# A change to a kernel

A Trainium2 kernel in Tile. Each change is traced through the code before it is run; then its result is given, and at the end why.

## The inputs

From the reference program:

~~~python
D_MODEL = 1024
BATCH = 1
SEQ = 128
DEPTH = 2
DEC_BATCH = 1
DEC_SEQ = 1024
PAST_LEN = 128
GRID_W = 64
D_MIX = D_MODEL
N_DIR = 2
RW_HEADS = 4
RW_HEAD = 64
RW_W = RW_HEADS * RW_HEAD
RW_DECAY_RANK = 64
RW_A_RANK = 64
RW_GATE_RANK = 128
RW_GN_EPS = 64e-5
RW_IN = 3 * RW_W + N_DIR * RW_DECAY_RANK + N_DIR * RW_A_RANK + RW_GATE_RANK
MLA_HEADS = 8
MLA_NOPE = 64
MLA_ROPE = 32
MLA_V = 64
MLA_Q_RANK = 256
MLA_KV_RANK = 128
MLA_W = MLA_HEADS * MLA_V
MLA_SCALE = (MLA_NOPE + MLA_ROPE) ** -0.5
ROPE_BASE = 10000.0
ROPE_AXIS_PAIRS = MLA_ROPE // 4
Q_BLOCK = 128
GM_GROUPS = 4
GM_GROUP_W = 64
GM_W = GM_GROUPS * GM_GROUP_W
CHUNK = 128
N_IN = RW_IN + MLA_Q_RANK + MLA_KV_RANK + MLA_ROPE + 2 * GM_W
D_FF = -(-8 * D_MODEL // (3 * 256)) * 256
ALPHA = (2 * DEPTH) ** 0.25
BETA = (8 * DEPTH) ** -0.25
F32 = jnp.float32
kernel_name = 'hybrid_rwkv7_mla_gmlp_diffusion_step'
~~~

The reference program's inputs, by name, type and shape:

~~~text
x_prompt: float32 [1, 128, 1024]
x_sample: float32 [1, 1024, 1024]
cache_ckv: float32 [1, 2, 128, 128]
cache_krope: float32 [1, 2, 128, 32]
state_rwkv: float32 [1, 2, 2, 4, 64, 64]
c: float32 [1, 1024]
c_ctx: float32 [1024]
ada_w: float32 [2, 1024, 6144]
ada_b: float32 [2, 6144]
w_in: float32 [2, 1024, 2080]
rw_conv: float32 [2, 3, 1152]
rw_w0: float32 [2, 2, 256]
rw_w2: float32 [2, 2, 64, 256]
rw_a0: float32 [2, 2, 256]
rw_a2: float32 [2, 2, 64, 256]
rw_g2: float32 [2, 128, 256]
rw_kk: float32 [2, 256]
rw_ka: float32 [2, 256]
rw_rk: float32 [2, 4, 64]
rw_gn_g: float32 [2, 256]
rw_gn_b: float32 [2, 256]
mla_q_norm: float32 [2, 256]
mla_q_up: float32 [2, 256, 768]
mla_kv_norm: float32 [2, 128]
mla_kv_up: float32 [2, 128, 1024]
gm_norm_g: float32 [2, 256]
gm_norm_b: float32 [2, 256]
gm_ws: float32 [2, 4, 128, 128]
gm_bs: float32 [2, 4, 128]
w_out: float32 [2, 1024, 1024]
ln1_g: float32 [2, 1024]
ln1_b: float32 [2, 1024]
ffn_w_in: float32 [2, 1024, 5632]
ffn_w_out: float32 [2, 2816, 1024]
ln2_g: float32 [2, 1024]
ln2_b: float32 [2, 1024]
~~~

## The kernel

This version passes the check below. Parts that the changes do not touch are left out, as marked.

~~~python
import math
from contextlib import ExitStack
import numpy as np
import concourse.bass as bass
import concourse.tile as tile
from concourse import mybir
F32 = mybir.dt.float32
F32R = mybir.dt.float32r
AF = mybir.ActivationFunctionType
ALU = mybir.AluOpType
AX = mybir.AxisListType
PSUM = bass.MemoryType.PSUM
DRAM = bass.MemoryType.DRAM
D = 1024
KD = D // 128
DEPTH = 2
T_LAT, T_CTX = 1024, 128
T = T_LAT + T_CTX
NT = T // 128
# ... lines 20 to 23 left out
D_FF = 2816
NF = D_FF // 128
ALPHA = (2 * DEPTH) ** 0.25
# ... lines 27 to 32 stand in the diff
_o = 0
for _n, _r in VECS:
    VOFF[_n] = _o
    _o += _r
NVEC = _o
COFF = {"ident": 0, "mask": 128, "q1": 256, "q2": 320, "bones": 384, "sel2": 512}
# ... lines 39 to 42 left out
def host_constants():
# ... lines 44 to 55 left out
    tok = np.arange(T_LAT)
# ... lines 57 to 63 left out
    rk = np.concatenate([cos, sin], 1).reshape(NT, 128, 32).transpose(1, 0, 2)
    return {"k_consts": out, "k_ropeq": np.ascontiguousarray(rq), "k_ropek": np.ascontiguousarray(rk)}
class Net:
    def __init__(self, ctx, tc, I, O, depth=DEPTH, dbg=None):
        self.ctx, self.tc, self.nc, self.I, self.O, self.depth, self.dbg = ctx, tc, tc.nc, I, O, depth, dbg
        self.uid = 0
        self.order = (0, 1, 2)
        self.flip = 0
    def pool(self, name, side=None, space=None, bufs=1):
# ... lines 73 to 75 left out
        if space is not None:
            kw["space"] = space
        st = ExitStack()
        p = st.enter_context(self.tc.tile_pool(**kw))
        return p, st.close
    def t(self, pool, shape, tag, dt=F32, bufs=None):
        self.uid += 1
        kw = dict(tag=tag, name=f"{tag}_{self.uid}")
        if bufs:
            kw["bufs"] = bufs
        return pool.tile(shape, dt, **kw)
    def psum(self, stream="ps"):
        b = self.banks[stream]
        b.append(b.pop(0))
        return self.t(self.ps, [128, 512], f"b{b[-1]}")
    def streams(self, **banks):
        self.banks = {k: [int(b) for b in x] for k, x in banks.items()}
    def mm3(self, out, terms):
        n = len(terms)
        mm = self.nc.tensor.matmul
        for i, (ah, al, bh, bl) in enumerate(terms):
            mm(out, ah, bh, start=(i == 0), stop=False)
            mm(out, ah, bl, start=False, stop=False)
            mm(out, al, bh, start=False, stop=(i == n - 1))
    def split(self, hi, lo, src, lo_eng=None):
        self.nc.scalar.copy(hi, src)
        (lo_eng or self.nc.vector).tensor_tensor(lo, src, hi.bitcast(F32), op=ALU.subtract)
    def copy(self, out, in_):
        self.flip ^= 1
        if self.flip:
            self.nc.scalar.copy(out, in_)
        else:
            self.nc.vector.tensor_copy(out, in_)
    def rsqrt(self, out, in_, n):
        self.nc.gpsimd.tensor_tensor(out, in_, self.mhalf[:, 0:n], op=ALU.pow)
    def dump(self, name, ap):
        if self.dbg is not None and name in self.O:
            self.nc.sync.dma_start(self.O[name], ap)
    def setup(self):
        nc = self.nc
        self.const, c0 = self.pool("const")
        self.ps, c1 = self.pool("ps", space=PSUM)
        self.streams(ps="0123", bg="67", mp="45")
        self.dram, c2 = self.pool("dram", space=DRAM)
        for c in (c0, c1, c2):
            self.ctx.callback(c)
# ... lines 122 to 124 left out
        self.ident, self.mask, self.q1, self.q2, self.bones = c("ident", 128), c("mask", 128), c("q1", 64), c("q2", 64), c("bones", 128)
# ... lines 126 to 129 left out
        d = lambda shape, tag, dt=F32: self.t(self.dram, shape, tag, dt)
        self.yd = d([128, 8, T], "yd")
        self.zA = d([NT, 128, 416], "zA")
        self.zd = d([128, 9, T], "zd")
# ... lines 134 to 139 left out
        self.rkd = d([128, 4, T], "rkd")
    def conditions(self, tmp):
        nc = self.nc
        cr = self.t(tmp, [16, 128], "cr")
# ... lines 144 to 146 left out
        nc.tensor.transpose(p[:, 0:16], cr, self.ident[0:16, 0:16])
# ... lines 148 to 150 left out
    def fill(self, tmp):
        nc = self.nc
        o = self.t(tmp, [128, T], "kk", bufs=2)[:, 0:520]
        nc.vector.memset(o, 0.0)
        self.xbd = [self.t(self.dram, [2, 2, 8, 4160], f"xbd{k}") for k in range(4)]
        for x in self.xbd:
# ... lines 157 to 159 left out
    def load_vecs(self, l, pool):
        nc = self.nc
        rows = self.t(pool, [NVEC, 128], "vrows")
        for i, (n, r) in enumerate(VECS):
            a = self.I[n][l]
            while len(a.shape) > 1:
                a = a.rearrange("a b c -> (a b c)") if len(a.shape) == 3 else a.rearrange("a b -> (a b)")
            nc.gpsimd.dma_start(rows[VOFF[n]:VOFF[n] + r], a.rearrange("(r p) -> r p", p=128))
# ... lines 168 to 172 left out
    def v(self, l, name, i=0, n=1):
        o = VOFF[name] + i
        return self.vec[l][:, o:o + n]
# ... lines 176 to 227 left out
    def to_h(self, i, rows, h, cols, tmp, bufs=2, halves=(0, 4), eng=None, act=False):
# ... lines 229 to 254 left out
    def split_w(self, r, a, tiles=None, eng=None, parts=1):
# ... lines 256 to 274 left out
    def project_a(self, l, tmp, ada=None, rows=None):
# ... lines 276 to 296 left out
        for g in groups:
            ps = {b: [self.psum("mp" if b == 1 and j and rows else "ps")[:, 0:416] for j in range(3)] for b in g}
# ... lines 299 to 315 left out
    def project_cols(self, l, tmp, tmp2):
        nc = self.nc
        where = [ZR[0], ZR[1], ZK[0], ZK[1], ZV[0], ZV[1], None, None, ZG]
        rows = (slice(0, 64), slice(64, 128))
# ... lines 320 to 323 left out
        hv = self.t(tmp2, [128, 8], "rhv")
# ... lines 325 to 444 left out
    def gated_mlp(self, l, tmp, gwT, gbs, gng):
# ... lines 446 to 476 left out
        def gu(i, p):
# ... lines 478 to 488 left out
    def mla_prep(self, l):
# ... lines 490 to 507 left out
        for i in range(NT):
# ... lines 509 to 515 left out
            nc.vector.tensor_scalar(ss[:, 0:1], ss[:, 0:1], 1.0 / 256, 1e-6, op0=ALU.mult, op1=ALU.add)
            nc.vector.tensor_scalar(ss[:, 1:2], ss[:, 1:2], 1.0 / 128, 1e-6, op0=ALU.mult, op1=ALU.add)
# ... lines 518 to 528 left out
            co = ropek[:, i, 0:16].rearrange("p (o c) -> p o c", o=1).to_broadcast([128, 2, 16])
            si = ropek[:, i, 16:32].rearrange("p (o c) -> p o c", o=1).to_broadcast([128, 2, 16])
# ... lines 531 to 534 left out
            nc.gpsimd.tensor_tensor(kr[:, 0, 16:32], kr[:, 0, 16:32], kr[:, 1, 0:16], op=ALU.add)
            p = self.psum("mp")
            for k in range(3):
                nc.tensor.transpose(p[:, 128 * k:128 * k + 128], zt[:, 128 * k:128 * k + 128], self.ident)
            nc.tensor.transpose(p[0:32, 384:512], kr[:, 0, :], self.ident)
# ... lines 540 to 545 left out
        nc.tensor.transpose(p[:, 0:128], cc[:, 0:128], self.ident)
        nc.tensor.transpose(p[0:32, 128:256], cc[:, 128:160], self.ident)
# ... lines 548 to 563 left out
        for pr in range(4):
            w = slice(128 * pr, 128 * pr + 128)
            for c0, n in ((0, 512), (512, 512), (1024, 256)):
                p = self.psum("mp")
                s = slice(c0, c0 + n)
                self.mm3(p[:, 0:n], [(kvh[:, 0, w], kvl[:, 0, w], ckh[:, s], ckl[:, s])])
# ... lines 570 to 573 left out
        for g0 in range(0, 10, 2):
            o = self.t(kp, [128, 2, 512], "ko", F32R, bufs=3).bitcast(F32)
            for g in range(2):
                p = self.psum("mp")
                s = slice(128 * (g0 + g), 128 * (g0 + g) + 128)
                self.mm3(p, [(ckh[:, s], ckl[:, s], kvh[:, 1], kvl[:, 1])])
                self.copy(o[:, g], p)
# ... lines 581 to 585 left out
        wr = [self.t(kp, [128, 2, 2, 8, 32], f"wr{x}", F32R) for x in "hl"]
        for k in range(2):
# ... lines 588 to 593 left out
            for x in range(2):
                a = wr[x][:, k].bitcast(F32)
                nc.scalar.mul(wr[x][:, k, 1, :, 0:16], a[:, 0, :, 16:32], -1.0)
                nc.scalar.copy(wr[x][:, k, 1, :, 16:32], a[:, 0, :, 0:16])
        for b in range(NB):
# ... lines 599 to 601 left out
            def up(w, x0, x1):
                p = self.psum("mp")
                self.mm3(p[:, 0:BLK], [(w[0][:, k][x0].rearrange(x1), w[1][:, k][x0].rearrange(x1), zqh[:, k, bs], zql[:, k, bs]) for k in range(2)])
# ... lines 605 to 611 left out
            for hg in range(2):
                pc = up(wr, (slice(None), 0, slice(4 * hg, 4 * hg + 4)), "p h n -> p (h n)")
# ... lines 614 to 616 left out
                nc.vector.tensor_tensor(f, pc[:, 0:BLK], cosin[:, 0], op=ALU.mult)
                nc.vector.tensor_tensor(g, pn[:, 0:BLK], cosin[:, 1], op=ALU.mult)
                nc.gpsimd.tensor_tensor(f, f, g, op=ALU.add)
# ... lines 620 to 625 left out
    def mla(self, l, ap):
        nc = self.nc
        def load(h, q0, kT):
            lat = q0 < T_LAT
            nq = 512 if lat else 128
            nt = nq // 128
            x_ = "" if lat else "c"
            t = q_tiles[x_].pop(0)
            q_tiles[x_].append(t)
            nc.gpsimd.memset(t[96:97, 0].bitcast(F32), 0.0)
            nc.sync.dma_start(t[0:96].bitcast(F32), self.qd[h, :, :, q0:q0 + nq])
            qT = t[:, 0], t[:, 1]
            mx = self.t(ap, [128, 4, 3], "mx" + x_, bufs=3)
            m = 128 if lat else 132
            def score(p, i, k0, n):
                nc.tensor.matmul(p[:, 0:n], qT[0][:, 128 * i:128 * i + 128], kT[0][:, k0:k0 + n], start=True, stop=True)
# ... lines 642 to 644 left out
                nc.vector.tensor_reduce(mx[:, i, c:c + 1], p, axis=AX.X, op=ALU.max)
            def narrow():
                p = self.psum("as")
# ... lines 648 to 686 stand in the diff
            def normalise():
                p = self.psum("as")
# ... lines 689 to 695 stand in the diff
                    nc.scalar.dma_start(self.yd[c, 2 + h // 2, q0 + w * i:q0 + w * i + w], o[64 * i:64 * i + 64, 0:w])
            return normalise
        def head(h):
            vt = self.t(ap, [128, 10, 64], "vt", bufs=2)
            nc.sync.dma_start(vt, self.vd[:, :, 64 * h:64 * h + 64].rearrange("g p n -> p g n"))
            kT = k_tiles[h % 2]
            nc.sync.dma_start(kT[0:64].bitcast(F32), self.kd[h])
            return (kT[:, 0], kT[:, 1]), vt
        eye = self.t(ap, [128, 133], "eye", F32R)
        nc.vector.tensor_copy(eye[:, 0:128], self.ident)
        ones = self.t(ap, [128, 64], "ones")
        nc.vector.memset(ones, 1.0)
        q_tiles = {x: [self.t(ap, [NQR, 2, nq], f"qT{x}{i}", F32R) for i in range(n)] for x, nq, n in (("", 512, 3), ("c", 128, 2))}
        k_tiles = [self.t(ap, [NQR, 2, NK], f"kT{i}", F32R) for i in range(2)]
        for t in [*k_tiles, *q_tiles[""], *q_tiles["c"]]:
            nc.gpsimd.memset(t[96:128].bitcast(F32), 0.0)
        for t in k_tiles:
            nc.vector.memset(t[96:97, 0].bitcast(F32), 1.0)
# ... lines 714 to 720 stand in the diff
            h, qs = units[n]
            if h not in heads:
                heads[h] = head(h)
            blocks.append([(q0, *load(h, q0, heads[h][0])) for q0 in qs])
            return [f for b in blocks[n] for f in b[2]]
# ... lines 726 to 742 stand in the diff
        nc.gpsimd.dma_start(g2, self.I["rw_g2"][l])
        hv = self.t(rp, [128, 4], "rhv")
        nc.vector.tensor_scalar(hv[:, 0:2], self.v(l, "rw_ka", 0, 2), -1.0, None, op0=ALU.mult)
        nc.vector.tensor_scalar(hv[:, 2:4], self.v(l, "rw_ka", 0, 2), -1.0, 1.0, op0=ALU.mult, op1=ALU.add)
        brk = self.t(rp, [128, 2, 128], "brk")
        for ct in range(2):
            nc.vector.tensor_scalar(brk[:, ct], self.bones, self.v(l, "rw_rk", ct), None, op0=ALU.mult)
        Q = self.t(rp, [128, 8, 64], "Q")
        nc.gpsimd.memset(Q, 0.0)
# ... lines 752 to 754 left out
        p = self.psum("rc")
        for ct in range(2):
            for d in range(2):
                nc.tensor.transpose(p[:, 64 * (2 * ct + d):64 * (2 * ct + d) + 64], sl[:, d, 2 * ct:2 * ct + 2].rearrange("p a b -> p (a b)"), self.ident[0:64, 0:64])
        S_lat = self.t(rp, [128, 2, 2, 64], "S", bufs=3)
        nc.vector.tensor_copy(S_lat.rearrange("p c u v -> p (c u v)"), p[:, 0:256])
# ... lines 761 to 786 stand in the diff
                    for ct in range(2):
                        nc.tensor.transpose(p[0:64, 128 * (2 * d + ct):128 * (2 * d + ct) + 128], state[True][:, ct, d, :], self.ident)
                so = self.t(rp, [64, 512], "so")
                nc.vector.tensor_copy(so, p[0:64])
                nc.scalar.dma_start(self.O["o_state"][0, l].rearrange("d h v k -> v (d h) k"), so.rearrange("p (a k) -> p a k", k=64))
# ... lines 792 to 801 stand in the diff
        n = 128
        rows = (slice(0, 64), slice(64, 128))
        ch = lambda a: a.rearrange("p c (j t) -> p c j t", t=C)
        cc = lambda a: a.rearrange("p (j c) t -> p c j t", j=2)
# ... lines 806 to 813 stand in the diff
            rev = (lambda a: a) if d == 0 else (lambda a: a[..., ::-1])
            z = self.t(rp, [128, 6, 128], "zin", bufs=2)
            nc.sync.dma_start(z, self.zd[:, 0:6, tn])
            sz = self.t(rp, [128, 4, 128], "szin", bufs=2)
            nc.sync.dma_start(sz, self.sd[:, d, :, fn])
            for h in range(2):
                nc.sync.dma_start(UV[rows[h], h, d], self.vtd[d, h, :, fn.start // C:fn.start // C + 2].rearrange("p j c v -> p (j c) v"))
# ... lines 821 to 824 left out
            nc.scalar.activation(cc(pb[:, :, 1:]), ch(cu), AF.Exp, scale=-LAM)
            nc.gpsimd.tensor_copy(EP[:, d], pb[:, :, C])
            ip = self.t(rp, [128, 2, 128], "pr_i")
            nc.scalar.activation(ip, cu, AF.Exp, scale=LAM)
            kd = self.t(rp, [128, 2, 128], "pr_k")
            for ct in range(2):
                nc.scalar.activation(kd[:, ct], ta[:, ct], AF.Identity, scale=hv[:, ct:ct + 1], bias=hv[:, 2 + ct:3 + ct])
            nc.vector.tensor_tensor(kd, kd, k, op=ALU.mult)
            ar = self.t(rp, [128, 4, 128], f"AR{d}", bufs=4)
            bk = self.t(rp, [128, 4, 192], f"BK{d}")
            AR[d], BK[d] = ar, bk
# ... lines 836 to 839 left out
            nc.gpsimd.tensor_tensor(ta, ta, kk, op=ALU.mult)
            nc.vector.tensor_tensor(cc(bk[:, :, 64:128]), ch(ta), ch(ip), op=ALU.mult)
# ... lines 842 to 863 stand in the diff
        diag = lambda a: a.rearrange("g j (b r) -> (g j b) r", b=4)[:, 0:1024].rearrange("q (s t) -> q s t", t=64)[:, :, 0:16]
        full = lambda a: a[:, 0:4096].rearrange("j (s t) -> s j t", t=64)
        ltd = self.t(self.dram, [2, 8, 4160], "ltd", bufs=2)
        for g in range(2):
            nc.sync.dma_start(full(ltd[g]), M1[rows[g], 1 - g, :, :, 0:64].rearrange("p c u t -> p (c u) t"))
        Db = self.t(rp, [64, 16, 16], "Db", bufs=2)
        nc.sync.dma_start(Db, diag(ltd))
        Xb = self.t(rp, [64, 2, 16, 16], "Xb")
        X = Xb[:, 0]
        nc.gpsimd.memset(X, 0.0)
        nc.gpsimd.memset(X.rearrange("p a b -> p (a b)")[:, 0:256:17], 1.0)
        nc.vector.tensor_copy(X[:, 1, 0:1], Db[:, 0, 1:2])
        for t_ in range(2, 16):
            pr = self.t(rp, [64, 240], "pr_x", bufs=2)
            pp = pr[:, 0:t_ * t_].rearrange("p (j s) -> p j s", s=t_)
            Lr = Db[:, 0:t_, t_].rearrange("p (o s) -> p o s", o=1).to_broadcast([64, t_, t_])
# ... lines 880 to 886 stand in the diff
            for g in range(2):
                nc.sync.dma_start(xz[rows[g], x], full(xd[x, g]))
        return xz
    def rw_double(self, rp, M1, xz, Q):
        nc = self.nc
        rows = (slice(0, 64), slice(64, 128))
        L = lambda j, rg, g, c: M1[rg, 1 - g, j // 2, j % 2, c]
# ... lines 894 to 926 stand in the diff
        p4 = lambda p: p[:, 0:256].rearrange("p (c u t) -> p c u t", c=2, u=2)
        for j in range(2):
            S = state[is_ctx]
            p = p4(self.psum("rc"))
            for g, ct, u, rg in gu:
                h, ro, cj = 1 - g, oth[g], 2 * j + ct
                nc.tensor.matmul(p[rg, ct, u], M1[ro, h, cj, u, 0:64], UV[ro, h, u, cj, :], start=True, stop=(S is None))
                if S is not None:
# ... lines 935 to 955 stand in the diff
                tmp = self.t(rp, [128, 2, 2, 64], "St")
                nc.vector.tensor_tensor(tmp, ps_, S, op=ALU.add)
                nc.vector.tensor_tensor(Sn, tmp, pc, op=ALU.mult)
            else:
                nc.vector.tensor_tensor(Sn, ps_, pc, op=ALU.mult)
            state[is_ctx] = Sn
            tf = t0 + C * j
            tb = T - f0 - C * j - C
            yf, yb = (Y[:, a // 128, :, a % 128:a % 128 + C] for a in (tf, tb))
            if (tf < 512) if not is_ctx else (j == 0):
                nc.scalar.copy(yf, po[:, :, 0])
                nc.scalar.copy(yb, po[:, :, 1, ::-1])
# ... lines 968 to 1020 stand in the diff
        for x, n in enumerate("gb"):
            nc.gpsimd.dma_start(gb[:, x], self.I[f"{name}_{n}"][l:l + 1].to_broadcast([128, D]))
        if factor is not None:
            nc.gpsimd.tensor_scalar(gb, gb, factor, None, op0=ALU.mult)
        return gb
    def normalise(self, z, tmp, pieces=1):
        nc = self.nc
        st = self.t(tmp, [128, 2, 6], "lst", bufs=3)
        for h in range(2):
            nc.vector.bn_stats(st[:, h], z[:, 512 * h:512 * h + 512])
        mv = self.t(tmp, [128, 2], "lmv", bufs=3)
        nc.vector.bn_aggr(mv, st)
        rs = self.t(tmp, [128, 2], "lrs", bufs=3)
        nc.vector.tensor_scalar(rs[:, 0:1], mv[:, 1:2], 1e-5, None, op0=ALU.add)
        self.rsqrt(rs[:, 0:1], rs[:, 0:1], 1)
        nc.vector.scalar_tensor_tensor(rs[:, 1:2], mv[:, 0:1], -1.0, rs[:, 0:1], op0=ALU.mult, op1=ALU.mult)
        for n in range(pieces):
            w = slice(D * n // pieces, D * (n + 1) // pieces)
            nc.scalar.activation(z[:, w], z[:, w], AF.Identity, scale=rs[:, 0:1], bias=rs[:, 1:2])
    def load_y(self, l, y, k, ring, a=0, e=T):
        r = self.raw(e - a, ring)
        self.nc.scalar.dma_start(r, self.yd[:, k, a:e])
# ... lines 1043 to 1047 left out
    def w_out(self, l, lnp, y, ws, gate, cols, wp):
# ... lines 1049 to 1055 left out
        def product(i, ns):
            if i == 8:
                gates.append(self.gate(l, 0, 1, lnp))
# ... lines 1059 to 1062 left out
            for n in ns:
# ... lines 1064 to 1066 left out
                self.mm3(p[:, 0:256], [(hh[:, k, s], hl[:, k, s], wh[:, k], wl[:, k]) for k in (6, 7, 0, 1, 2, 3, 4, 5)])
                nc.vector.tensor_tensor(zs[i][:, w], p[:, 0:256], gates[-1][:, w], op=ALU.mult)
        def finish(i):
            if i % 3 == 0:
                self.h2[i // 3] = self.hy()
            z = zs[i]
            x = self.t(lnp, [128, D], "xres")
            if l == 0:
                nc.scalar.dma_start(x, self.x_tile(i))
                nc.vector.scalar_tensor_tensor(z, x, ALPHA, z, op0=ALU.mult, op1=ALU.add)
            else:
                nc.scalar.dma_start(x, self.x[i])
                nc.vector.tensor_tensor(x, x, gp[:, 0], op=ALU.mult)
                nc.vector.tensor_tensor(x, x, gp[:, 1], op=ALU.add)
                nc.vector.tensor_tensor(z, z, x, op=ALU.add)
            self.normalise(z, lnp)
            self.to_h(i, z, self.h2[i // 3], cols, lnp, eng=nc.vector, act=True)
            (nc.vector if i > 6 else nc.gpsimd).tensor_tensor(z, z, gb[:, 0], op=ALU.mult)
            (nc.vector if i > 6 else nc.gpsimd).tensor_tensor(z, z, gb[:, 1], op=ALU.add)
            nc.scalar.dma_start(x1[i], z)
# ... lines 1087 to 1089 left out
        for i in range(NT):
            product(i, [3] if i < 3 else range(4))
            finish(i)
# ... lines 1093 to 1100 left out
    def ffn(self, l, lnp, extra, first):
        nc = self.nc
        accp, close_acc = self.pool("acc", "right")
        acc = [self.t(accp, [128, D], "acc", bufs=NT) for _ in range(NT)]
        fp, close = self.pool("ff", "right")
# ... lines 1106 to 1116 left out
        def part_in(f, b):
# ... lines 1118 to 1121 left out
            self.mm3(g[:, 0:BLK], [(wh[:, k, 0:128], wl[:, k, 0:128], hh[:, k], hl[:, k]) for k in range(KD)])
            self.mm3(u[:, 0:BLK], [(wh[:, k, 128:256], wl[:, k, 128:256], hh[:, k], hl[:, k]) for k in range(KD)])
# ... lines 1124 to 1127 left out
        def part_out(f):
            wh, wl = chunk_out(f)
            for i in range(NT):
                s = slice(128 * i, 128 * i + 128)
                for h in range(2):
                    w = slice(512 * h, 512 * h + 512)
                    p = self.psum()
                    self.mm3(p, [(hid[f + e][0][:, s], hid[f + e][1][:, s], wh[:, e, w], wl[:, e, w]) for e in range(2)])
                    if f == 0:
                        self.copy(acc[i][:, w], p)
                    else:
                        nc.vector.tensor_tensor(acc[i][:, w], acc[i][:, w], p, op=ALU.add)
            del hid[f], hid[f + 1]
        def before_last():
            for i in (8, *range(8)):
                if i in (8, 0):
                    gate = self.gate(l, 1, i // 8, lnp)
                nc.gpsimd.tensor_tensor(acc[i], acc[i], gate, op=ALU.mult)
                x = self.t(lnp, [128, D], "xres")
                nc.scalar.dma_start(x, self.x[i])
                nc.vector.scalar_tensor_tensor(acc[i], x, ALPHA, acc[i], op0=ALU.mult, op1=ALU.add)
            return gate
        for f in range(0, NF, 2):
            if f == 0:
                chunk_in(0)
                chunk_in(1)
                for f_ in range(2):
                    for b in self.order:
                        part_in(f_, b)
            else:
                chunk_in(f)
                for b in self.order:
# ... lines 1160 to 1165 left out
                for b in self.order:
# ... lines 1167 to 1169 left out
        last = l == self.depth - 1
        if last:
# ... lines 1172 to 1174 left out
        x2 = None if last else self.t(self.dram, [NT, 128, D], "x2")
        self.h = []
        for i in range(NT):
            if i == 8:
                gate = self.gate(l, 1, 1, lnp)
            z = acc[i]
            s = slice(128 * i, 128 * i + 128)
            for h in range(2):
                w = slice(512 * h, 512 * h + 512)
                p = self.psum()
                self.mm3(p, [(hid[NF - 4 + 2 * a + e][0][:, s], hid[NF - 4 + 2 * a + e][1][:, s], ws[a][0][:, e, w], ws[a][1][:, e, w]) for a in range(2) for e in range(2)])
                g = self.t(fp, [128, 512], "fs", bufs=2)
                nc.vector.tensor_tensor(g, p, gate[:, w], op=ALU.mult)
                (nc.vector if last and i > 6 else nc.gpsimd).tensor_tensor(z[:, w], z[:, w], g, op=ALU.add)
            if last:
                pieces = 4 if i == NT - 1 else 1
                self.normalise(z, lnp, pieces)
                for n in range(pieces):
                    w = slice(D * n // pieces, D * (n + 1) // pieces)
                    (nc.vector if i > 6 and n % 2 == 0 else nc.gpsimd).tensor_tensor(z[:, w], z[:, w], gb[:, 0, w], op=ALU.mult)
                    (nc.gpsimd if n % 2 else nc.vector).tensor_tensor(z[:, w], z[:, w], gb[:, 1, w], op=ALU.add)
# ... lines 1196 to 1198 left out
            if last:
                pass
            else:
                nc.scalar.dma_start(x2[i], z)
                if i % 3 == 0:
                    self.h.append(self.hy())
                self.to_h(i, z, self.h[i // 3], cols, lnp)
        self.x = x2
        close()
# ... lines 1208 to 1213 left out
    def run(self):
# ... lines 1215 to 1220 left out
        xp, close = self.pool("x0", "right")
        self.h = [self.hy() for _ in range(NB)]
        xs = {}
        def first_ada(*ns):
            for n in ns:
                self.ada(0, n, ap, ring=ring, rows=4)
        def rows(g, e):
# ... lines 1228 to 1234 left out
        for l in range(self.depth):
            self.streams(ps="0123", bg="67", mp="45")
            zp, close_z = self.pool("zr", "left")
            self.project_a(l, zp, *(() if l else (first_ada, rows)))
            close_z()
            if l == 0:
                self.load_vecs(0, self.adp)
                close()
                for n in range(4, 10):
                    self.ada(0, n, ap, "mp", ring=ring, rows=4)
# ... lines 1245 to 1252 left out
            self.gated_mlp(l, cp, *gc)
            close_c()
            close_gc()
# ... lines 1256 to 1264 stand in the diff
            y = {b: self.hy() for b in self.order}
            wp, close_w = self.pool("wo", "left")
            rp, close_r = self.pool("wr", "left")
# ... lines 1268 to 1274 left out
                if n < 3:
                    ws[n] = self.split_w(raw[n], KD, [self.t(wp, [128, 2048], f"wo{x}", F32R) for x in range(2)] if n == 2 else None, nc.vector)
            row = lambda k, *part: lambda: self.load_y(l, y, k, ring(), *part)
# ... lines 1278 to 1300 stand in the diff
            self.streams(ps="45673", bg="012")
            lnp, close_ln = self.pool("ln", "right")
            xp, close_x = self.pool("wx", "right")
# ... lines 1304 to 1313 left out
            todo = [(0, n) for n in range(10, 12)] if l == 0 else []
            if nl < self.depth:
                todo += [(nl, n) for n in range(12)]
            def extra(i):
                if i == 0 and nl < self.depth:
                    self.load_vecs(nl, self.adp)
                for a in todo[:2 if len(todo) > 10 - i else 1]:
                    self.ada(*a, self.adp, ring=(lnp, 1, "fx"))
                    todo.pop(0)
# ... lines 1323 to 1326 left out
def build(tc, I, O, depth=DEPTH, dbg=None):
    with ExitStack() as ctx:
        Net(ctx, tc, I, O, depth, dbg).run()
_INS = ['x_prompt', 'x_sample', 'cache_ckv', 'cache_krope', 'state_rwkv', 'c', 'c_ctx', 'ada_w', 'ada_b', 'w_in', 'rw_conv',
        'rw_w0', 'rw_w2', 'rw_a0', 'rw_a2', 'rw_g2', 'rw_kk', 'rw_ka', 'rw_rk', 'rw_gn_g', 'rw_gn_b', 'mla_q_norm', 'mla_q_up',
        'mla_kv_norm', 'mla_kv_up', 'gm_norm_g', 'gm_norm_b', 'gm_ws', 'gm_bs', 'w_out', 'ln1_g', 'ln1_b', 'ffn_w_in',
        'ffn_w_out', 'ln2_g', 'ln2_b']
_OUTS = {"o_prompt": (1, T_CTX, D), "o_sample": (1, T_LAT, D), "o_ckv": (1, DEPTH, T_CTX, 128), "o_krope": (1, DEPTH, T_CTX, 32),
         "o_state": (1, DEPTH, 2, 4, 64, 64)}
def kernel(**inputs):
    import concourse.bacc as _bacc
    from concourse.bass_utils import run_bass_kernel_spmd as _run
    nc = _bacc.Bacc("TRN2", target_bir_lowering=False, num_devices=1)
    arrays, I, O = {}, {}, {}
# ... lines 1341 to 1344 left out
    for name, a in arrays.items():
        I[name[3:-5]] = nc.dram_tensor(name, a.shape, mybir.dt.from_np(a.dtype), kind="ExternalInput").ap()
    for name, shape in _OUTS.items():
        O[name] = nc.dram_tensor(f"{name}_dram", shape, F32, kind="ExternalOutput").ap()
# ... lines 1349 to 1352 left out
~~~

## The check

Each version is built for the chip and then run in the instruction-level simulator with its race detector on. The run must end, and the outputs must be finite and agree with the reference within bounds. A version can fail by a data race, a semaphore race, a deadlock, NaN or inf, wrong values, a read of memory that it has not written, or a refusal by the build. The simulator fills memory that was never written with NaN and refuses most reads of bytes that still belong to an earlier tile. Tile gives a tile its slot at its first write; tiles of one tag take their slots in the order in which the code first writes them, while other ready work may be reordered; a deadlock over slots is found when the kernel is built.

## Change 1, to the kernel above

~~~diff
--- before.py
+++ after.py
@@ -27,6 +27,7 @@
 LAM = math.exp(-0.5)
 MLA_SCALE = 96 ** -0.5
 C = 64
+RW_PACE = 1.7
 VECS = [("ln1_g", 8), ("ln1_b", 8), ("ln2_g", 8), ("ln2_b", 8), ("rw_conv", 27), ("rw_w0", 4), ("rw_a0", 4),
         ("rw_kk", 2), ("rw_ka", 2), ("rw_rk", 2), ("rw_gn_g", 2), ("rw_gn_b", 2), ("mla_q_norm", 2), ("mla_kv_norm", 1)]
 VOFF = {}
@@ -648,39 +649,23 @@
                 for i in range(nt):
                     score(p[:, 128 * i:], i, T if lat else T_LAT, 128)
                 nc.vector.tensor_reduce(mx[:, 0:nt, 2] if lat else eye[:, m:m + 1], p[:, 0:nq].rearrange("p (i k) -> p i k", i=nt), axis=AX.X, op=ALU.max)
-            def last():
                 if lat:
                     nc.vector.tensor_reduce(eye[:, m:m + nt], mx[:, 0:nt], axis=AX.X, op=ALU.max)
+            def last():
                 p = self.psum("as")
                 for i in range(nt):
                     nc.tensor.matmul(p[0:97, 128 * i:128 * i + 128], eye[:, m + i - 96:m + i + 1], eye[:, 0:128], start=True, stop=True)
                 nc.scalar.mul(qT[0][96:97, 0:nq], p[96:97, 0:nq], -1.0)
             steps = [lambda i=i, c=c: wide(i, c) for i in range(nt) for c in range(2)] if lat else []
             return qT, [*steps, narrow, last]
-        def attend(h, q0, kT, vt, qT, steps, slots):
-            nq, kts = (512, [*range(8), 9]) if q0 < T_LAT else (128, [8])
+        def scores(kT, qT, kt_, nq, P):
+            ks = slice(128 * kt_, 128 * kt_ + 128)
+            p = self.psum("as")
+            self.mm3(p[:, 0:nq], [(kT[0][:, ks], kT[1][:, ks], qT[0], qT[1])])
+            nc.scalar.activation(P[:, 0:nq], p[:, 0:nq], AF.Exp, scale=MLA_SCALE)
+        def finish(h, q0, nq, po, acc):
             w = min(nq, 256)
             parts = range(nq // w)
-            po = self.psum("po")
-            acc = self.t(ap, [128, 512], "acc", bufs=2)
-            for n, kt_ in enumerate(kts):
-                ks = slice(128 * kt_, 128 * kt_ + 128)
-                P = self.t(ap, [128, 512], "P", bufs=3) if n else acc
-                p = self.psum("as")
-                self.mm3(p[:, 0:nq], [(kT[0][:, ks], kT[1][:, ks], qT[0], qT[1])])
-                nc.scalar.activation(P[:, 0:nq], p[:, 0:nq], AF.Exp, scale=MLA_SCALE)
-                slots[0] -= 1
-                for _ in range(-(-len(steps) // (slots[0] + 1))):
-                    steps.pop(0)()
-                for i in parts:
-                    nc.tensor.matmul(po[64 * i:64 * i + 64, 0:w], vt[:, kt_], P[:, w * i:w * i + w], start=(n == 0), stop=(kt_ == kts[-1]))
-                if n:
-                    nc.gpsimd.tensor_tensor(acc[:, 0:nq], acc[:, 0:nq], P[:, 0:nq], op=ALU.add)
-                if n == 1 or len(kts) == 1:
-                    while late:
-                        late.pop(0)()
-                if n % 3 == 2 and n < 8:
-                    yield
             r = slice(0, 64 * len(parts))
             o = self.t(ap, [128, 256], "o", bufs=2)
             nc.scalar.copy(o[r, 0:w], po[r, 0:w])
@@ -689,7 +674,8 @@
                 for i in parts:
                     nc.tensor.matmul(p[64 * i:64 * i + 64, 0:w], ones, acc[:, w * i:w * i + w], start=True, stop=True)
                 rc = self.t(ap, [128, 256], "rc")
-                nc.vector.reciprocal(rc[r, 0:w], p[r, 0:w])
+                nc.scalar.activation(rc[r, 0:w], p[r, 0:w], AF.Ln)
+                nc.scalar.activation(rc[r, 0:w], rc[r, 0:w], AF.Exp, scale=-1.0)
                 nc.gpsimd.tensor_tensor(o[r, 0:w], rc[r, 0:w], o[r, 0:w], op=ALU.mult)
                 c = slice(64 * (h % 2), 64 * (h % 2) + 64)
                 for i in parts:
@@ -714,7 +700,7 @@
             nc.sync.dma_start(t[64:96].bitcast(F32), self.krd)
         units = [(h, q) for h in range(8) for q in ([0], [T_LAT, 512])]
         heads, blocks, late = {}, [], []
-        self.units = 0
+        self.written = 0
         def prepare(n):
             if n >= len(units):
                 return []
@@ -726,17 +712,49 @@
         for n in range(2):
             for f in prepare(n):
                 f()
+        yield
+        todo = []
         for n, (h, _) in enumerate(units):
-            steps = prepare(n + 2)
-            slots = [sum(9 if q0 < T_LAT else 1 for q0, _, _ in blocks[n])]
-            for q0, qT, _ in blocks[n]:
-                late.append((yield from attend(h, q0, *heads[h], qT, steps, slots)))
-            for f in steps:
-                f()
-            self.units = n + 1
-            yield
+            if n < 3:
+                self.tables()
+            todo += prepare(n + 2)
+            kT, vt = heads[h]
+            q0, qT, _ = blocks[n][-1]
+            po = self.psum("po")
+            acc = self.t(ap, [128, 512], "acc", bufs=2)
+            for g, kts in enumerate(([0, 1, 2], [3, 4], [5, 6], [7, 9])):
+                ctx = blocks[n][0] if g == 0 and len(blocks[n]) > 1 else None
+                if ctx:
+                    accc = self.t(ap, [128, 128], "accc", bufs=2)
+                    scores(kT, ctx[1], 8, 128, accc)
+                Ps = [self.t(ap, [128, 512], "P", bufs=4) if k else acc for k in kts]
+                for k, P in zip(kts, Ps):
+                    scores(kT, qT, k, 512, P)
+                for _ in range(-(-len(todo) // (5 - g)) if n < 14 else len(todo)):
+                    todo.pop(0)()
+                yield
+                if ctx:
+                    pc = self.psum("as")
+                    nc.tensor.matmul(pc[0:64, 0:128], vt[:, 8], accc[:, 0:128], start=True, stop=True)
+                    fc = finish(h, ctx[0], 128, pc, accc)
+                for k, P in zip(kts, Ps):
+                    for i in range(2):
+                        nc.tensor.matmul(po[64 * i:64 * i + 64, 0:256], vt[:, k], P[:, 256 * i:256 * i + 256], start=(k == 0), stop=(k == 9))
+                    if k:
+                        nc.gpsimd.tensor_tensor(acc, acc, P, op=ALU.add)
+                if g == 1:
+                    while late:
+                        late.pop(0)()
+                    self.written = n
+                if ctx:
+                    late.append(fc)
+                if g == 3:
+                    late.append(finish(h, q0, 512, po, acc))
+                yield
         for f in late:
             f()
+    def tables(self):
+        self.tc.keep_in_program_order(self.nc.scalar.preload_act_table_set("natural_log_exp_and_others"))
     def rwkv(self, l, rp, other):
         nc = self.nc
         g2 = self.t(rp, [128, 256], "rg2")
@@ -761,26 +779,53 @@
         state = {True: None, False: S_lat}
         Y = self.t(rp, [128, NT, 2, 128], "Y")
         segs = [(T_LAT, 0, True)] + [(128 * i, T_CTX + 128 * i, False) for i in range(8)]
-        ahead = 3
-        ready, xz, post = {}, {}, []
-        def attend(n):
-            for _ in range(n):
+        n = len(segs)
+        ready, xz, prep, double, post = {}, {}, {}, {}, []
+        def start(i):
+            if i < n:
+                prep[i] = self.rw_prep(segs[i], rp, hv)
+                ready[i] = next(prep[i])
+        def go(stream, i):
+            if i in stream:
+                next(stream[i], None)
+        def solve(i):
+            if i < n:
+                xz[i] = self.rw_solve(rp, ready[i][3], self.xbd[i % 4])
+                double[i] = self.rw_double(rp, ready[i][3], xz[i], Q)
+        pace = [0.0]
+        def slot(*work):
+            pace[0] += RW_PACE
+            while pace[0] >= 1:
+                pace[0] -= 1
                 next(other, None)
-        for n in range(len(segs) + ahead):
-            if n < len(segs):
-                ready[n] = self.rw_prep(segs[n], rp, hv)
-                attend(2 if n < ahead else 1)
-                xz[n] = self.rw_solve(rp, ready[n][3], self.xbd[n % 4])
-            i = n - ahead
-            if i >= 0:
-                self.rw_double(rp, ready[i][3], xz[i], Q)
-                attend(2)
-            for b in post:
-                self.rw_post(l, [b], rp, Y, g2, brk)
+            for f, *a in work:
+                f(*a)
+        next(other)
+        start(0)
+        slot((go, prep, 0))
+        slot((go, prep, 0), (solve, 0), (start, 1))
+        slot((go, prep, 0))
+        slot((go, prep, 1))
+        slot((go, prep, 1), (solve, 1))
+        slot((go, prep, 1))
+        for _ in range(4):
+            slot((go, double, 0))
+        for i in range(n):
+            scan = self.rw_scan(segs[i], rp, Y, state, xz[i], *ready[i])
+            j = i + 2
+            def turn(x):
+                next(scan, None)
+            posts = [self.rw_post(l, b, rp, Y, g2, brk) for b in post]
             post = []
-            if i < 0:
-                continue
-            self.rw_scan(segs[i], rp, Y, state, xz.pop(i)[:, 1].rearrange("p (c u) t -> p c u t", u=2), *ready.pop(i))
+            def posting():
+                for p in posts:
+                    next(p, None)
+            slot((turn, 0), (start, j))
+            slot((turn, 0), (go, prep, j), (posting,))
+            slot((turn, 0), (go, prep, j), (solve, j), (go, double, i + 1))
+            slot((turn, 0), (go, prep, j), (go, double, i + 1), (posting,))
+            slot((turn, 0), (go, double, i + 1), (posting,))
+            slot((turn, 0), (go, double, i + 1), (posting,))
             if i == 0:
                 p = self.psum("rc")
                 for d in range(2):
@@ -792,10 +837,10 @@
                 post.append(8)
             if i >= 5:
                 post += [8 - i, i - 1]
-            attend(1)
-        self.banks["ra"] = [4, 5]
-        for b in post:
-            self.rw_post(l, [b], rp, Y, g2, brk)
+            ready.pop(i), xz.pop(i)
+        posts = [self.rw_post(l, b, rp, Y, g2, brk) for b in post]
+        for _ in range(4):
+            slot(*((next, p, None) for p in posts))
     def rw_prep(self, seg, rp, hv):
         nc = self.nc
         t0, f0, is_ctx = seg
@@ -806,8 +851,8 @@
         AR, BK = {}, {}
         EP = self.t(rp, [128, 2, 4], "EP", bufs=4)
         UV = self.t(rp, [128, 2, 2, 4, 64], "UV", bufs=4)
-        M1 = self.t(rp, [128, 2, 4, 2, 128], "M1", bufs=4)
-        BT = self.t(rp, [128, 2, 4, 2, 64], "BT", bufs=4)
+        M1 = self.t(rp, [128, 2, 4, 2, 128], "M1", bufs=3)
+        BT = self.t(rp, [128, 2, 4, 2, 64], "BT", bufs=3)
         for d in range(2):
             lo = t0 if d == 0 else T - f0 - n
             tn, fn = slice(lo, lo + n), slice(t0, t0 + n) if d == 0 else slice(f0, f0 + n)
@@ -842,22 +887,25 @@
             rk = self.t(rp, [128, 2, 128], "pr_r")
             nc.gpsimd.tensor_tensor(rev(rk), kd, r, op=ALU.mult)
             nc.scalar.dma_start(self.rkd[:, 2 * d:2 * d + 2, tn], rk)
+        yield AR, EP, UV, M1, BT
         bks = (slice(0, 128), slice(64, 192))
+        for j in range(2):
+            ps = [self.psum("ra").rearrange("p (c t) -> p c t", t=128) for _ in range(2)]
+            for ct in range(2):
+                for u in range(2):
+                    for h in range(2):
+                        nc.tensor.matmul(ps[h][:, 2 * ct + u], BK[u][rows[h], 2 * j + ct, bks[h]], AR[u][rows[h], 2 * j + ct], start=True, stop=True)
+            for h in range(2):
+                nc.vector.tensor_tensor(M1[:, h, 2 * j:2 * j + 2].rearrange("p c u t -> p (c u) t"), ps[h], self.mask.rearrange("p (o t) -> p o t", o=1).to_broadcast([128, 4, 128]), op=ALU.mult)
+            yield
+        ps = [self.psum("ra") for _ in range(2)]
+        for cj in range(4):
+            for u in range(2):
+                for h in range(2):
+                    o = 64 * (2 * cj + u)
+                    nc.tensor.transpose(ps[h][:, o:o + 64], BK[u][rows[h], cj, bks[h]], self.ident[rows[h], rows[h]])
         for h in range(2):
-            for j in range(2):
-                p = self.psum("ra").rearrange("p (c t) -> p c t", t=128)
-                for ct in range(2):
-                    for u in range(2):
-                        nc.tensor.matmul(p[:, 2 * ct + u], BK[u][rows[h], 2 * j + ct, bks[h]], AR[u][rows[h], 2 * j + ct], start=True, stop=True)
-                nc.vector.tensor_tensor(M1[:, h, 2 * j:2 * j + 2].rearrange("p c u t -> p (c u) t"), p, self.mask.rearrange("p (o t) -> p o t", o=1).to_broadcast([128, 4, 128]), op=ALU.mult)
-        for h in range(2):
-            p = self.psum("ra")
-            for cj in range(4):
-                for u in range(2):
-                    o = 64 * (2 * cj + u)
-                    nc.tensor.transpose(p[:, o:o + 64], BK[u][rows[h], cj, bks[h]], self.ident[rows[h], rows[h]])
-            nc.scalar.copy(BT[:, h].rearrange("p c u k -> p (c u k)"), p)
-        return AR, EP, UV, M1, BT
+            nc.scalar.copy(BT[:, h].rearrange("p c u k -> p (c u k)"), ps[h])
     def rw_solve(self, rp, M1, xd):
         nc = self.nc
         rows = (slice(0, 64), slice(64, 128))
@@ -880,7 +928,7 @@
             nc.vector.tensor_tensor(pp, X[:, 0:t_, 0:t_].rearrange("p s j -> p j s"), Lr, op=ALU.mult)
             nc.vector.tensor_reduce(X[:, t_, 0:t_], pp, axis=AX.X, op=ALU.add)
         nc.vector.tensor_copy(Xb[:, 1], X.rearrange("p a b -> p b a"))
-        xz = self.t(rp, [128, 2, 8, 64], "xz", bufs=4)
+        xz = self.t(rp, [128, 2, 8, 64], "xz", bufs=3)
         for x in range(2):
             nc.sync.dma_start(diag(xd[x]), Xb[:, x])
         for x in range(2):
@@ -894,33 +942,37 @@
         half = lambda a, h: a.rearrange("p j (b h t) -> p j b h t", b=2, h=2)[:, :, :, h]
         jg = [(j, g) for j in range(8) for g in range(2)]
         def bank():
-            return self.psum("rb")[:, 0:256].rearrange("p (j b t) -> p j b t", b=2, t=16)
+            return self.psum("ra")[:, 0:256].rearrange("p (j b t) -> p j b t", b=2, t=16)
         p = bank()
         for j, g in jg:
             nc.tensor.matmul(p[rows[g], j], L(j, rows[g], g, slice(0, 64)), half(xz[rows[g], 0], 0)[:, j], start=True, stop=True)
         m = half(self.q1.rearrange("p (o t) -> p o t", o=1), 0)
         nc.vector.tensor_tensor(half(Q, 0), p, m.to_broadcast([128, 8, 2, 16]), op=ALU.mult)
-        p = self.psum("rb").rearrange("p (x j b t) -> p x j b t", x=2, b=2, t=16)
+        yield
+        p = self.psum("ra").rearrange("p (x j b t) -> p x j b t", x=2, b=2, t=16)
         for j, g in jg:
             nc.tensor.matmul(p[rows[g], 0, j], xz[rows[g], 1, j], half(Q[rows[g]], 0)[:, j], start=True, stop=True)
             nc.tensor.matmul(p[rows[g], 1, j], Q[rows[g], j], half(xz[rows[g], 1], 1)[:, j], start=True, stop=True)
         for x in range(2):
             nc.vector.tensor_tensor(half(xz[:, x], x), half(xz[:, x], x), p[:, x], op=ALU.add)
+        yield
         A, B = ([slice(64 * g + o, 64 * g + o + 32) for g in range(2)] for o in (0, 32))
-        q = self.psum("rb")[:, 0:256].rearrange("p (j t) -> p j t", t=32)
+        q = self.psum("ra")[:, 0:256].rearrange("p (j t) -> p j t", t=32)
         for j, g in jg:
             nc.tensor.matmul(q[B[g], j], L(j, A[g], g, slice(32, 64)), xz[A[g], 0, j, 0:32], start=True, stop=True, tile_position=(64 * g, 64 * g + 32))
-        Q2 = self.t(rp, [128, 8, 32], "St")
+        Q2 = self.t(rp, [128, 8, 32], "Q2")
         nc.vector.tensor_copy(Q2[B[0]], q[B[0]])
         nc.scalar.copy(Q2[B[1]], q[B[1]])
-        q = self.psum("rb")[:, 0:256].rearrange("p (j t) -> p j t", t=32)
+        yield
+        q = self.psum("ra")[:, 0:256].rearrange("p (j t) -> p j t", t=32)
         for j, g in jg:
             nc.tensor.matmul(q[A[g], j], Q2[B[g], j], xz[B[g], 1, j, 32:64], start=True, stop=True, tile_position=(64 * g + 32, 64 * g))
         nc.vector.tensor_copy(xz[A[0], 1, :, 32:64], q[A[0]])
         nc.scalar.copy(xz[A[1], 1, :, 32:64], q[A[1]])
-    def rw_scan(self, seg, rp, Y, state, X2, AR, EP, UV, M1, BT):
+    def rw_scan(self, seg, rp, Y, state, xz, AR, EP, UV, M1, BT):
         nc = self.nc
         t0, f0, is_ctx = seg
+        X2 = xz[:, 1].rearrange("p (c u) t -> p c u t", u=2)
         rows = (slice(0, 64), slice(64, 128))
         oth = (slice(64, 128), slice(0, 64))
         gu = [(g, ct, u, rows[g]) for ct in range(2) for u in range(2) for g in range(2)]
@@ -935,21 +987,23 @@
                     nc.tensor.matmul(p[rg, ct, u], AR[u][ro, cj, 0:64], S[ro, ct, u, :], start=False, stop=True)
             R = self.t(rp, [128, 2, 2, 64], "R", bufs=2)
             nc.scalar.copy(R, p)
+            yield
             p = p4(self.psum("rc"))
             for g, ct, u, rg in gu:
                 nc.tensor.matmul(p[rg, ct, u], X2[rg, 2 * j + ct, u, :], R[rg, ct, u, :], start=True, stop=True)
             js = slice(2 * j, 2 * j + 2)
             nc.scalar.copy(UV[0:64, 1, :, js].rearrange("p u c v -> p c u v"), p[0:64])
             nc.vector.tensor_copy(UV[64:128, 0, :, js].rearrange("p u c v -> p c u v"), p[64:128])
+            yield
             ps_ = p4(self.psum("rc"))
             for h, ct, u, rg in gu:
                 nc.tensor.matmul(ps_[rg, ct, u], BT[:, h, 2 * j + ct, u, :], UV[:, h, u, 2 * j + ct, :], start=True, stop=True)
             po = p4(self.psum("rc"))
-            for h, ct, u, rg in gu:
-                cj = 2 * j + ct
-                nc.tensor.matmul(po[rg, ct, u], UV[:, h, u, cj, :], M1[:, h, cj, u, 64:128], start=True, stop=(S is None))
-                if S is not None:
-                    nc.tensor.matmul(po[rg, ct, u], S[rg, ct, u, :], AR[u][rg, cj, 64:128], start=False, stop=True)
+            for n, (h, ct, u, rg) in enumerate(gu):
+                nc.tensor.matmul(po[rg, ct, u], UV[:, h, u, 2 * j + ct, :], M1[:, h, 2 * j + ct, u, 64:128], start=(n < 2 or S is None), stop=(S is None), skip_group_check=True)
+            if S is not None:
+                for h, ct, u, rg in gu:
+                    nc.tensor.matmul(po[rg, ct, u], S[rg, ct, u, :], AR[u][rg, 2 * j + ct, 64:128], start=False, stop=True, skip_group_check=True)
             Sn = self.t(rp, [128, 2, 2, 64], "S", bufs=3)
             pc = EP[:, :, 2 * j:2 * j + 2].rearrange("p u (c o) -> p c u o", o=1).to_broadcast([128, 2, 2, 64])
             if S is not None:
@@ -968,53 +1022,50 @@
             else:
                 nc.vector.tensor_tensor(yf, yf, po[:, :, 0], op=ALU.add)
                 nc.vector.tensor_tensor(yb, yb, po[:, :, 1, ::-1], op=ALU.add)
-    def rw_post(self, l, blocks, rp, Y, g2, brk):
-        nc = self.nc
-        nb = len(blocks)
-        n = 256 * nb
-        y = Y[:, blocks[0]:blocks[-1] + 1:max(1, blocks[-1] - blocks[0])]
-        shape = [128, nb, 2, 128]
-        rk = self.t(rp, [128, nb, 4, 128], "po_rk")
-        vg = self.t(rp, [128, nb, 3, 128], "po_v")
-        for i, b in enumerate(blocks):
-            s = slice(128 * b, 128 * b + 128)
-            nc.sync.dma_start(rk[:, i], self.rkd[:, :, s])
-            nc.sync.dma_start(vg[:, i], self.zd[:, 6:9, s])
+            if j == 0:
+                yield
+    def rw_post(self, l, b, rp, Y, g2, brk):
+        nc = self.nc
+        y = Y[:, b]
+        s = slice(128 * b, 128 * b + 128)
+        rk = self.t(rp, [128, 4, 128], "po_rk")
+        vg = self.t(rp, [128, 3, 128], "po_v")
+        nc.sync.dma_start(rk, self.rkd[:, :, s])
+        nc.sync.dma_start(vg, self.zd[:, 6:9, s])
         def bank():
-            return self.psum("ra")[:, 0:n].rearrange("p (b c t) -> p b c t", b=nb, c=2)
+            return self.psum("ra")[:, 0:256].rearrange("p (c t) -> p c t", c=2)
         def tmp(tag):
-            return self.t(rp, [128, nb, 2, 128], tag)
+            return self.t(rp, [128, 2, 128], tag)
         p = bank()
-        for i in range(nb):
-            nc.tensor.matmul(p[:, i], self.bones, y[:, i], start=True, stop=True)
+        nc.tensor.matmul(p, self.bones, y, start=True, stop=True)
         yc = tmp("po_y")
         nc.vector.scalar_tensor_tensor(yc, p, -1.0 / 64, y, op0=ALU.mult, op1=ALU.add)
         sq = tmp("po_t")
         nc.scalar.activation(sq, yc, AF.Square)
+        yield
         p = bank()
         nc.tensor.matmul(p, self.bones, sq, start=True, stop=True)
-        s = tmp("po_t")
-        nc.vector.tensor_scalar(s, p, 1.0 / 64, 64e-5, op0=ALU.mult, op1=ALU.add)
-        nc.scalar.activation(s, s, AF.Sqrt)
-        nc.vector.reciprocal(s, s)
-        nc.gpsimd.tensor_tensor(yc, yc, s, op=ALU.mult)
+        q = tmp("po_t")
+        nc.vector.tensor_scalar(q, p, 1.0 / 64, 64e-5, op0=ALU.mult, op1=ALU.add)
+        nc.scalar.activation(q, q, AF.Ln, scale=2.0 ** -50)
+        nc.scalar.activation(q, q, AF.Exp, scale=-0.5, bias=-25 * math.log(2.0))
+        nc.gpsimd.tensor_tensor(yc, yc, q, op=ALU.mult)
         for ct in range(2):
-            nc.vector.tensor_scalar(yc[:, :, ct], yc[:, :, ct], self.v(l, "rw_gn_g", ct), self.v(l, "rw_gn_b", ct), op0=ALU.mult, op1=ALU.add)
+            nc.vector.tensor_scalar(yc[:, ct], yc[:, ct], self.v(l, "rw_gn_g", ct), self.v(l, "rw_gn_b", ct), op0=ALU.mult, op1=ALU.add)
+        yield
         p = bank()
-        for i in range(nb):
-            for ct in range(2):
-                for d in range(2):
-                    nc.tensor.matmul(p[:, i, ct], brk[:, ct], rk[:, i, 2 * d + ct], start=(d == 0), stop=(d == 1))
-        b = tmp("po_t")
-        nc.vector.tensor_tensor(b, p, vg[:, 0:nb, 0:2], op=ALU.mult)
-        nc.gpsimd.tensor_tensor(yc, yc, b, op=ALU.add)
+        for ct in range(2):
+            for d in range(2):
+                nc.tensor.matmul(p[:, ct], brk[:, ct], rk[:, 2 * d + ct], start=(d == 0), stop=(d == 1))
+        q = tmp("po_t")
+        nc.vector.tensor_tensor(q, p, vg[:, 0:2], op=ALU.mult)
+        nc.gpsimd.tensor_tensor(yc, yc, q, op=ALU.add)
+        yield
         p = bank()
-        for i in range(nb):
-            for ct in range(2):
-                nc.tensor.matmul(p[:, i, ct], g2[:, 128 * ct:128 * ct + 128], vg[:, i, 2], start=True, stop=True)
+        for ct in range(2):
+            nc.tensor.matmul(p[:, ct], g2[:, 128 * ct:128 * ct + 128], vg[:, 2], start=True, stop=True)
         nc.vector.tensor_tensor(yc, yc, p, op=ALU.mult)
-        for i, b in enumerate(blocks):
-            nc.scalar.dma_start(self.yd[:, 0:2, 128 * b:128 * b + 128], yc[:, i])
+        nc.scalar.dma_start(self.yd[:, 0:2, s], yc)
     def ln_rows(self, l, name, pool, factor=None, tag="lngb", bufs=None):
         nc = self.nc
         gb = self.t(pool, [128, 2, D], tag, bufs=bufs)
@@ -1256,9 +1307,11 @@
             for c in self.span:
                 c()
             rp, close_r = self.pool("rw", "left")
-            self.streams(**{"as": "012", "po": "3", "ra": "4", "rb": "5", "rc": "67"})
+            self.streams(**{"as": "012", "po": "3", "ra": "45", "rc": "67"})
             ap, close_m = self.pool("at", "right")
             other = self.mla(l, ap)
+            order = ExitStack()
+            order.enter_context(self.tc.manual_schedule(engines={mybir.EngineType.PE}))
             self.rwkv(l, rp, other)
             close_r()
             self.open_span()
@@ -1278,23 +1331,22 @@
             loads = [row(6), row(7), lambda: load_w(0), row(0), row(1), lambda: load_w(1), lambda: load_w(2)]
             gate = self.gate(l, 0, 0, wp)
             cols = self.mod_norm(l, 3, "ln1", l, wp)
-            seen = steps = 0
+            seen = 0
             for _ in other:
-                for f in loads[:2]:
+                for f in loads[:1]:
                     f()
-                loads = loads[2:]
-                ready = (self.units - 1) // 4
+                loads = loads[1:]
+                ready = self.written // 4
                 if ready > seen:
                     loads += [row(k) for k in range(2 + seen, 2 + ready)]
                     seen = ready
-                if steps == self.units == 15:
+                if self.written == 15 and ready == 3:
                     loads += [row(5, 0, 512)]
-                    steps = 0
-                else:
-                    steps = self.units
+                    self.written = seen = 16
             loads += [lambda: load_w(3), row(5, 512, T)]
             for f in loads:
                 f()
+            order.close()
             self.dump("d_y", self.yd)
             self.dump("d_zd", self.zd)
             close_m()
~~~

### Trace

1. The hunks in order.
 - `RW_PACE = 1.7` is a new constant.
 - `load`: the reduction into `eye` moves from `last` into `narrow`.
 - `attend` becomes `scores` and `finish`. Tags are `P` (now 4 slots), `acc` (2), `accc` (2), `o` (2) and `rc` (1); banks are `as` and `po`.
 - The reciprocal becomes Ln then Exp. `self.units` becomes `self.written`; `tables` is added.
 - `rwkv`: `slot` interleaves the generators `prep`, `double`, `scan` and `post`, and calls `solve` whole.
 - `rw_prep` gains yields; `M1` and `BT` go from 4 slots to 3, and `xz` likewise.
 - `rw_double` moves to banks `ra`, with its own tag `Q2`.
 - `rw_scan` gains yields and new start flags for `po`.
 - `rw_post` handles one block and yields three times; its tags are `po_rk`, `po_v`, `po_y` and `po_t`.
 - Streams: `ra` is now banks 4 and 5, `rb` is gone. `manual_schedule(engines={PE})` surrounds the section. The `written` loop feeds the loads.

2. Segment pipeline. Is every part done before its reader? `start(0)` runs `rw_prep` to its first yield. The next two `go` calls write `M1` for j=0 and j=1, and only then does `solve(0)` read `M1`. The third writes `BT`. In the loop, `start(j)` is in slot 1, the `go` calls in slots 2, 3 and 4, and `solve(j)` follows the second of them. `rw_scan` has five yields and gets six `turn` calls; `rw_double` has three and gets four `go` calls. At i=0, `double[1]` runs in slots 3 to 6, so `xz[1]` is ready for i=1. At i=8, j=10 and `double[9]` do not exist, and the guards skip them. Readers follow writers.

3. Three slots of `M1`, `BT` and `xz`. Segments i, i+1 and i+2 are live together; i+2 takes the slot of i-1, whose scan ended with the sixth `turn` of the previous trip. Three suffice.

4. `BK{d}` has one slot, and `start(1)` precedes the third `go(prep, 0)`, whose transposes still read `BK` of segment 0. Does this block? The write of the new `BK` waits for those transposes. They stand on TensorE ahead of any matmul that reads the new `BK` (that is `go(prep, 1)`, a slot later), and their `ra` banks are freed by mask multiplies of segment 0. Nothing they need waits on the new tile, so it closes.

5. New flags for `po` in `rw_scan`. With S present, `start=(n < 2 ...)`: n=0 is g=0 (partitions 0-63), n=1 is g=1 (64-127). The Trainium skill's PSUM page says `first_mm` clears the bits of the whole bank on the written quadrants, and a later matmul without it overwrites where clear and adds where set. So n=2 to 7 overwrite their own columns and the S terms then add. Correct values. With S None every matmul starts and nothing accumulates.

6. Attention slots. `acc` of unit n is last read by the `late` entry run at g=1 of n+1; two slots suffice. For `o` in a unit with a context block: `fc` takes one at g=1 while the previous unit's is still held, `late` then frees the previous, and g=3 takes that slot. `P` needs two or so per group, and four exist. The bank `po` is copied into `o` by `finish` before the next unit's first matmul into it. These close.

7. The post generators. How many run together? `post.append(8)` gives one at i=1. From i=5, `post += [8 - i, i - 1]`: i=5 gives [3, 4], so at i=6 `posts` holds two generators, A for block 3 and B for block 4. `posting` calls `next` on both each time, so the code order is A1 B1 (slot 2), A2 B2 (slot 4), A3 B3, A4 B4.

8. Their tiles. `tmp(tag)` is `self.t(rp, [128, 2, 128], tag)` without `bufs`; `rp` is `self.pool("rw", "left")`, whose signature has `bufs=1`. So `po_rk`, `po_v`, `po_y` and `po_t` have one slot each. The body of `pool` is partly left out, but the kernel passes `bufs` explicitly wherever it wants more.

9. Is A's `yc` free when B1 writes its own? A1 writes `yc` in `po_y`. It is read or rewritten in A2 (`yc * q`), A3, and A4 (`nc.scalar.dma_start(self.yd[:, 0:2, s], yc)`). Its release depends on all of these. B1's `scalar_tensor_tensor(yc, p, ...)` is the first write of the next `po_y` tile, so it waits for A4's DMA.

10. Can A reach A4 without B1's `yc`? TensorE is in program order: A1, B1, A2, B2, A3, B3, A4. B2's `matmul(p, self.bones, sq)` reads `sq` of B, which is `Square(yc)` of B, which waits for A4. A3's and A4's matmuls stand behind B2 on TensorE. So B2 waits for A4 and A4 waits for B2.

11. Would the cycle go away if the TensorE order were looser? The `po_t` tiles are first written in code order: `sq` of A, `sq` of B, then `q` of A. `q` of A must follow `sq` of B, which needs `yc` of B, hence the release of A's `yc`, hence A2's multiply by `q` of A. The cycle closes a second time through the slots alone. `po_rk` adds a milder wait: B's load waits for A3's `brk` matmuls. Before, each post ran whole, `self.rw_post(l, [b], ...)`, so A was finished before B began.

12. The last posts are [0, 7], driven by `slot(*((next, p, None) for p in posts))` four times, in the same interleaving.

13. Other new operands: Ln and Exp are ScalarE functions reading PSUM or SBUF, and the skill's ScalarE page has exp and ln sharing `natural_log_exp_and_others`. The immediate `bias=-25 * math.log(2.0)` is allowed by the engine according to that page; whether the builder takes this constant is not visible. `scale=2.0 ** -50` brings q down, and the bias undoes it: exp(-0.5·(ln q - 50 ln 2) - 25 ln 2) = q^-0.5. Values agree.

14. Weighing: the pipeline of segments, the accumulate flags and the attention slots hold. The pair of interleaved posts over one-slot tags forms a cycle independent of timing, first at segment trip i=6 of layer 0, and the scheduler would meet it while building. An unseen builder refusal of the bias constant is the lesser risk. The forecast is a deadlock over slots.

Verdict before the run: it deadlocks (chance of passing: 4 in 100).

### Result

The version deadlocked.

~~~text
DeadlockException: Deadlock detected!
Tile wr_1798_9617 (needed by I-9618, InstDMACopy from kernel.py::254) is waiting for a slot of tag 'wr' of pool 'wr' (bufs=1); all of that tag's slots are held by wr_1792_9583.
Tile po_v_1484_8081 (needed by I-8083, InstDMACopy from kernel.py::1034) is waiting for a slot of tag 'po_v' of pool 'rw' (bufs=1); all of that tag's slots are held by po_v_1479_8071.
Tile po_rk_1483_8080 (needed by I-8082, InstDMACopy from kernel.py::1033) is waiting for a slot of tag 'po_rk' of pool 'rw' (bufs=1); all of that tag's slots are held by po_rk_1478_8070.
Tile vt_1632_8882 (needed by I-8883, InstDMACopy from kernel.py::686) is waiting for a slot of tag 'vt' of pool 'at' (bufs=2); all of that tag's slots are held by vt_1294_7177, vt_1463_8006.
Tile po_y_1486_8086 (needed by I-8087, InstTensorScalarPtr from kernel.py::1042) is waiting for a slot of tag 'po_y' of pool 'rw' (bufs=1); all of that tag's slots are held by po_y_1481_8076.
Tile b5_1500_8152 (needed by I-8154, InstMatmult from kernel.py::897) is waiting for a slot of tag 'b5' of pool 'ps' (bufs=1); all of that tag's slots are held by b5_1485_8084.
If the tiles on a line above must be live at the same time, raise bufs= for their tag or give some of them another tag.
  line 1401, in kernel: with tile.TileContext(nc, schedule_with_timeline_sim=True) as tc:
~~~

## Trying a fix

Steps 7 to 11 found this fault. The `po_y` line shows it: `po_y_1486`, first written at `kernel.py::1042` by the second post, waits for the one slot held by `po_y_1481` of the first. `po_rk_1483` and `po_v_1484` wait likewise. Two slots per tag, `po_t` included, match the two interleaved generators.

~~~diff
--- before.py
+++ after.py
@@ -1029,6 +1029,6 @@
         y = Y[:, b]
         s = slice(128 * b, 128 * b + 128)
-        rk = self.t(rp, [128, 4, 128], "po_rk")
-        vg = self.t(rp, [128, 3, 128], "po_v")
+        rk = self.t(rp, [128, 4, 128], "po_rk", bufs=2)
+        vg = self.t(rp, [128, 3, 128], "po_v", bufs=2)
         nc.sync.dma_start(rk, self.rkd[:, :, s])
         nc.sync.dma_start(vg, self.zd[:, 6:9, s])
@@ -1036,5 +1036,5 @@
             return self.psum("ra")[:, 0:256].rearrange("p (c t) -> p c t", c=2)
         def tmp(tag):
-            return self.t(rp, [128, 2, 128], tag)
+            return self.t(rp, [128, 2, 128], tag, bufs=2)
         p = bank()
         nc.tensor.matmul(p, self.bones, y, start=True, stop=True)
~~~

Each post then keeps its own `yc`. In `po_t`, `q` of A needs only `sq` of A read by its matmul, and later tiles follow the same turn. The slots add 5632 bytes per partition, less than the 16384 freed by `M1`, `BT` and `xz`, against 1024 for `Q2` and 3072 in pool `at`. What remains is a second fault hidden by the deadlock, in the left-out loads or in the values. Chance of passing: 82 in 100.

The patched version passed the check.

The run confirms that two slots per `po_*` tag let the build finish and the values agree; the patched version was not run on a chip. The patch cures the fault and keeps the interleaving, giving up 5632 bytes per partition. No tag was tested alone: by the code `po_rk` closes no cycle, since its release needs only A3's matmuls, which precede B3's. Calling the post generators one after another, those of the last posts [0, 7] after the loop included, would also mend it, at the cost of their overlap.

## Why change 1 failed

The rule comes from the code and the message: a one-slot tag cannot serve two generators that take turns when the first holds its tile until a step that stands behind work waiting for the second's tile. The kernel before the change kept one slot safely because each post ran whole in `for b in post`.

On a chip. The build stops while the instructions are being ordered, so no program exists and nothing reaches a chip.

The trace in hindsight. Steps 7 to 10 decided it. Step 11's second cycle through `po_t` follows from the code, though the message does not list that tag.

Step 6 is false in "`fc` takes one at g=1". `ctx` is set only when g is 0, so `fc` takes its `o` at g=0, and `late`, to which `fc` is already appended, runs both at g=1. Two slots still suffice.

Step 8 rested on the partly left-out `pool`; the message's `bufs=1` settles it for the three tags it lists. Step 13's doubt about the bias constant is settled: the patched version keeps it and passes. The trip and layer in step 14 are not named by the message.

To carry over. When a helper that ran whole becomes a generator and several are advanced in turn, count for each of its tags how many instances are live between yields, and compare that with the tag's `bufs`, following which later step of the first instance frees the slot.
